# A change to a kernel

A Trainium2 kernel in raw Bass for eight cores. Each change is traced through the code before it is run; then its result is given, and at the end why.

## The reference

~~~python
import jax, jax.numpy as jnp
from jax import lax
D_MODEL = 1024
BATCH = 2
SEQ = 16384
DEPTH = 4
N_MIXERS = 2
N_A = (DEPTH + 1) // 2
N_B = DEPTH // 2
CONV_WIDTH = 31
CONV_INNER = D_MODEL
POOL_INNER = D_MODEL
POOL_WINDOWS = (2, 4, 8, 16)
POOL_GROUPS = len(POOL_WINDOWS)
POOL_GC = POOL_INNER // POOL_GROUPS
RMS_EPS = 1e-6
LN_EPS = 1e-5
def rmsnorm(x, g):
    xf = x.astype(jnp.float32)
    y = xf * lax.rsqrt(jnp.mean(xf * xf, axis=-1, keepdims=True) + RMS_EPS)
    return (y * g.astype(jnp.float32)).astype(x.dtype)
def layernorm(x, g, b):
    xf = x.astype(jnp.float32)
    mu = jnp.mean(xf, axis=-1, keepdims=True)
    var = jnp.mean(jnp.square(xf - mu), axis=-1, keepdims=True)
    y = (xf - mu) * lax.rsqrt(var + LN_EPS)
    return (y * g.astype(jnp.float32) + b.astype(jnp.float32)).astype(x.dtype)
def conformer_conv_branch(h, w_in, dw, dw_b, ln_g, ln_b, w_out):
    p = jnp.einsum('bsd,de->bse', h, w_in)
    a, b, z = jnp.split(p, 3, axis=-1)
    u = a * jax.nn.sigmoid(b)
    u = lax.conv_general_dilated(
        u, dw[:, None, :].astype(u.dtype), window_strides=(1,),
        padding=[(CONV_WIDTH - 1, 0)],
        dimension_numbers=('NWC', 'WIO', 'NWC'),
        feature_group_count=CONV_INNER) + dw_b
    u = layernorm(u, ln_g, ln_b)
    u = jax.nn.silu(u) * jax.nn.silu(z)
    return jnp.einsum('bse,ed->bsd', u, w_out)
def multiscale_pool_branch(h, w_in, w_grp, b_grp, scale, w_out):
    p = jnp.einsum('bsd,de->bse', h, w_in)
    u, z = jnp.split(p, 2, axis=-1)
    S = u.shape[1]
    uf = u.astype(jnp.float32)
    cs = jnp.pad(jnp.cumsum(uf, axis=1), ((0, 0), (1, 0), (0, 0)))
    pos = jnp.arange(S, dtype=jnp.int32) + 1
    outs = []
    for g, w in enumerate(POOL_WINDOWS):
        sl = slice(g * POOL_GC, (g + 1) * POOL_GC)
        csg = cs[:, :, sl]
        upper = csg[:, 1:]
        lower = jnp.pad(csg[:, :S + 1 - w], ((0, 0), (w - 1, 0), (0, 0)))
        count = jnp.minimum(pos, w).astype(jnp.float32)[None, :, None]
        d = (upper - lower) / count - uf[:, :, sl]
        outs.append(jnp.einsum('bsc,cd->bsd', d.astype(u.dtype), w_grp[g]))
    y = (jnp.concatenate(outs, axis=-1) + b_grp) * scale
    y = y * jax.nn.silu(z)
    return jnp.einsum('bse,ed->bsd', y, w_out)
def setup_inputs(seed: int = 0) -> dict:
    key = jax.random.key(seed)
    ks = jax.random.split(key, 16)
    D, EA, EB = D_MODEL, CONV_INNER, POOL_INNER
    nrm = jax.random.normal
    f32 = jnp.float32
    return {
        "x": nrm(ks[0], (BATCH, SEQ, D), f32),
        "norm_g": 1.0 + 0.05 * nrm(ks[1], (DEPTH, D), f32),
        "final_g": 1.0 + 0.05 * nrm(ks[2], (D,), f32),
        "conv_w_in": nrm(ks[3], (N_A, D, 3 * EA), f32) * D ** -0.5,
        "conv_dw": nrm(ks[4], (N_A, CONV_WIDTH, EA), f32) * CONV_WIDTH ** -0.5,
        "conv_dw_b": 0.02 * nrm(ks[5], (N_A, EA), f32),
        "conv_ln_g": 1.0 + 0.05 * nrm(ks[6], (N_A, EA), f32),
        "conv_ln_b": 0.02 * nrm(ks[7], (N_A, EA), f32),
        "conv_w_out": nrm(ks[8], (N_A, EA, D), f32) * EA ** -0.5,
        "pool_w_in": nrm(ks[9], (N_B, D, 2 * EB), f32) * D ** -0.5,
        "pool_w_grp": nrm(ks[10], (N_B, POOL_GROUPS, POOL_GC, POOL_GC), f32) * POOL_GC ** -0.5,
        "pool_b_grp": 0.02 * nrm(ks[11], (N_B, EB), f32),
        "pool_scale": 1.0 + 0.1 * nrm(ks[12], (N_B, EB), f32),
        "pool_w_out": nrm(ks[13], (N_B, EB, D), f32) * EB ** -0.5,
    }
def reference(x, norm_g, final_g, conv_w_in, conv_dw, conv_dw_b, conv_ln_g,
              conv_ln_b, conv_w_out, pool_w_in, pool_w_grp, pool_b_grp,
              pool_scale, pool_w_out):
    h = x
    for i in range(DEPTH):
        hn = rmsnorm(h, norm_g[i])
        j = i // N_MIXERS
        if i % N_MIXERS == 0:
            y = conformer_conv_branch(hn, conv_w_in[j], conv_dw[j], conv_dw_b[j],
                                      conv_ln_g[j], conv_ln_b[j], conv_w_out[j])
        else:
            y = multiscale_pool_branch(hn, pool_w_in[j], pool_w_grp[j], pool_b_grp[j],
                                       pool_scale[j], pool_w_out[j])
        h = h + y
    return rmsnorm(h, final_g)
~~~

## The kernel

This version passes the check below. Parts that the changes do not touch are left out, as marked.

~~~python
import numpy as np
import concourse.bass as bass
import concourse.mybir as mybir
from concourse.bass_utils import run_bass_kernel_spmd
from contextlib import ExitStack
F32 = mybir.dt.float32
BF16 = mybir.dt.bfloat16
ALU = mybir.AluOpType
AF = mybir.ActivationFunctionType
NCORES = 8
D = 1024
NQ = 8
SEQ = 16384
TOK_PER_CORE = 4096
HALO = 128
# ... lines 16 to 18 left out
NT = 3
P = 8
S = 176
TT = P * S
S0 = (0, 64, 128)
LEN = (64, 64, 48)
N = (512, 512, 384)
XOFF = (0, 4096, 8192)
# ... lines 27 to 29 left out
HC = 4
US = S + HC
NLAY = 4
NG = NLAY * NT
# ... lines 34 to 50 left out
def layer(g):
    return g // NLAY, g % NLAY, (g % NLAY) // 2
def is_conv(g):
    return (g % NLAY) % 2 == 0
def conv_no(g):
    return 2 * (g // NLAY) + (g % NLAY) // 2
RING = []
PLACE = {}
EVICT = {}
# ... lines 60 to 116 left out
SKIP_AB = {0: 32, 2: 80}
SKIP_ZO = {0: 64, 1: 80, 2: 112, 3: 128}
def lo(g, c):
    return SKIP_AB.get(g, 0) if c == 0 else 0
def zo(g, c):
    return SKIP_ZO.get(g, 0) if c == 0 else 0
def wab(g, c):
    return N[c] - lo(g, c)
def wzo(g, c):
    return N[c] - zo(g, c)
def zs(g):
    return SKIP_ZO.get(g, 0) // P
def lo_rms(t, L, c):
    if L == 4:
        return HALO if t == 0 and c == 0 else 0
    return lo(4 * t + L, c)
RMS = []
for _t in range(NT):
    if _t == 0:
        RMS += [(0, 0, c) for c in range(3)]
    RMS += [(_t, L, c) for L in range(1, 4) for c in range(3)]
    if _t + 1 < NT:
        RMS += [(_t + 1, 0, c) for c in range(3)]
# ... lines 140 to 145 stand in the diff
    nc = bass.Bass("TRN2", target_bir_lowering=False, dynamic_dma_scratch_size=8192)
    x_d = nc.dram_tensor("x", [128, NT, 8 * TT], F32, kind="ExternalInput").ap()
    w_d = nc.dram_tensor("w", [NW, 128, 1024], F32, kind="ExternalInput").ap()
# ... lines 149 to 152 left out
    out_d = nc.dram_tensor("out", [128, NT, 8 * TT], F32, kind="ExternalOutput").ap()
    vd = nc.dram_tensor("vd", [8, 8, 128, S], BF16, kind="Internal").ap()
    lnd = nc.dram_tensor("lnd", [2 * TT], F32, kind="Internal").ap()
    wps = nc.dram_tensor("wps", [2, 8, 128, 2, 512], BF16, kind="Internal").ap()
    with ExitStack() as es:
# ... lines 158 to 161 left out
        x_sb = [sb(f"x{c}", [128, NQ, N[c]], F32) for c in range(3)]
        slot = [sb(f"slot{i}", [128, NQ, 512], BF16) for i in range(4)]
        vreg = sb("vreg", [128, 8 * TT], BF16)
        creg = sb("creg", [128, 32 * US + 24 * S], BF16)
# ... lines 166 to 170 left out
        rbreg = sb("rb", [128, 2 * TT + 2 * S], F32)
        band = [sb(f"band{i}", [128, 8 * NJ * 8], F32) for i in range(3)]
        hist = [sb(f"hist{j}", [128, NQ, P, HC], BF16) for j in range(2)]
        prevT = [sb(f"prevT{j}", [128, D], BF16) for j in range(2)]
        prm = sb("prm_sb", [128, NPRM], F32)
        PM = sb("PM", [128, 13, 128], BF16)
# ... lines 177 to 180 left out
        ps = [es.enter_context(nc.psum_tensor(f"ps{i}", [128, 512], F32)) for i in range(8)]
        v_ch = vreg[:].rearrange("r (q p s) -> r q p s", q=NQ, p=P)
        uT = vreg[:].rearrange("r (b c) -> r b c", b=NB)
        def part(reg, a, n, k):
            return reg[:, a:a + n * k].rearrange("r (k n) -> r k n", k=k)
        u_sb = [part(creg, i * 8 * US, US, P) for i in range(2)]
        uph = [part(creg, (2 + i) * 8 * US, US, 8) for i in range(2)]
# ... lines 188 to 193 stand in the diff
        s2 = sq[:, 1, 0:2 * S].bitcast(F32)
        xp = [creg[:, 0:8192].bitcast(F32).rearrange("r (k n) -> r k n", k=NQ),
              cwreg[:, 0:8192].bitcast(F32).rearrange("r (k n) -> r k n", k=NQ),
              part(rbreg, 0, 384, NQ)]
        stage = slot[3][:].rearrange("r k n -> r (k n)").rearrange("r (i h c) -> r i h c", i=4, h=2)
        m_rms, m_p, m_conv, m_stat, m_pool = map(sem, ("m_rms", "m_p", "m_conv", "m_stat", "m_pool"))
        a_sq, a_lg, a_r, a_tanh, a_sz, a_uT, a_vsq, a_mu2, a_lnl, a_lnr, a_y, a_hi, a_ho = map(
            sem, ("a_sq", "a_lg", "a_r", "a_tanh", "a_sz", "a_uT", "a_vsq", "a_mu2", "a_lnl", "a_lnr", "a_y", "a_hi", "a_ho"))
        v_bs, v_hn, v_fin, v_u, v_ph, v_fold, v_var, v_nmr, v_n1, v_n2, v_gate, v_pg, v_add, v_x = map(
            sem, ("v_bs", "v_hn", "v_fin", "v_u", "v_ph", "v_fold", "v_var", "v_nmr", "v_n1", "v_n2", "v_gate", "v_pg",
# ... lines 204 to 209 left out
        d_x = [[sem(f"d_x{c}_{i}") for i in range(2)] for c in range(3)]
        d_o = [sem(f"d_o{c}") for c in range(3)]
        d_uph = [sem(f"d_uph{i}") for i in range(2)]
        d_vw = [sem(f"d_vw{i}") for i in range(2)]
        d_v = [sem(f"d_v{i}") for i in range(8)]
        d_xp = [sem(f"d_xp{c}") for c in range(3)]
        d_band = [sem(f"d_band{i}") for i in range(3)]
        d_prev = [sem(f"d_prev{j}") for j in range(2)]
# ... lines 218 to 221 left out
        def hn(g, c):
            return slot[(2 * g + c) % 4][:, :, 0:N[c]]
        def sz(g, c):
            return slot[(2 * g + c + 3) % 4][:, :, 0:N[c]]
        def ph(ap):
            return ap.rearrange("r (p s) -> r p s", p=P)
        def phases(ap):
            return ap.rearrange("r (s p) -> r p s", p=P)
        def intime(ap):
            return ap.rearrange("r (p s) -> r s p", p=P)
        def half(n):
            return tmp[n // 2 % 2][:, n % 2, :]
        def vv(g, e, c):
            return v_ch[:, e, :, S0[c] + zo(g, c) // P:S0[c] + LEN[c]]
        def vv2(g, e, c):
            return v_ch[:, e:e + 2, :, S0[c] + zo(g, c) // P:S0[c] + LEN[c]]
        def row2(g, i, c):
            r = rb[c][:, i, :].rearrange("r (p s) -> r p s", p=P)[:, :, zo(g, c) // P:]
# ... lines 240 to 245 stand in the diff
                if n >= 4:
                    kind, count = RING[n - 4]
# ... lines 248 to 254 left out
            def rms(t, L, c):
                n = rms_no(t, L, c)
                if n:
                    q.wait_ge(a_lg, n)
                if L % 2 == 1 and c == 0:
                    q.wait_ge(v_nmr, conv_no(4 * t + L - 1) + 1)
                q.wait_ge(a_sq, 8 * n + 8)
                a = lo_rms(t, L, c)
                for k in range(NQ):
                    mm = q.matmul(out=ps[7][:, a:N[c]], lhsT=ones[:], rhs=sq[:, k, a:N[c]],
                                  start=(k == 0), stop=(k == NQ - 1))
                mm.then_inc(m_rms, 1)
            def proj_ab(g, e, c):
                for part in range(2):
# ... lines 269 to 271 left out
                    for k in range(NQ):
                        if e == 0 and part == 0:
                            q.wait_ge(v_hn, hn_no(g, c) + k + 1)
                        mm = q.matmul(out=o[:, 0:wab(g, c)], lhsT=wr[:, w, k * 128:k * 128 + 128],
                                      rhs=hn(g, c)[:, k, lo(g, c):], start=(k == 0), stop=(k == NQ - 1))
                    mm.then_inc(m_p, 1)
            def conv(g, e):
# ... lines 279 to 282 left out
                q.wait_ge(d_uph[w], 128 * (4 * n + e // 2 + 1))
                a = zs(g)
                for h in range(4):
# ... lines 286 to 288 left out
                    if m >= 3:
                        q.wait_ge(v_ph, m - 2)
                    for gr in (2 * h, 2 * h + 1):
                        for i in range(NJ):
                            mm = q.matmul(out=ps[4 + m % 3][:, (gr % 2) * S + a:(gr % 2) * S + S],
# ... lines 294 to 296 left out
                    mm.then_inc(m_conv, 1)
            def stat(g, e):
# ... lines 299 to 306 left out
                for gr in range(8):
# ... lines 308 to 310 left out
                    mm = q.matmul(out=ps[7][:, S + a:2 * S], lhsT=PM[:, 12, :], rhs=sqph[:, gr, a:], start=False,
                                  stop=end, skip_group_check=True)
                mm.then_inc(m_stat, 1)
            def fold(j, k, h):
# ... lines 315 to 318 left out
                for gi in (2 * h, 2 * h + 1):
                    for kk in range(2):
                        mm = q.matmul(out=o[:, (gi % 2) * 256:(gi % 2) * 256 + 256],
# ... lines 322 to 325 left out
                mm.then_inc(m_p, 1)
            def proj_z(g, c, e):
# ... lines 328 to 330 left out
                for k in range(NQ):
                    mm = q.matmul(out=o[:, 0:wzo(g, c)], lhsT=wr[:, w, k * 128:k * 128 + 128],
                                  rhs=hn(g, c)[:, k, zo(g, c):], start=(k == 0), stop=(k == NQ - 1))
                mm.then_inc(m_p, 1)
            def proj_u(g, h, b):
# ... lines 336 to 340 left out
                for k in range(NQ):
                    if h == 0 and i == 0:
                        q.wait_ge(v_hn, hn_no(g, c) + k + 1)
                    w = wslot(g, "U", 4 * h + k // 2)
                    mm = q.matmul(out=o[:, :], lhsT=hn(g, c)[:, k, 128 * i:128 * i + 128],
                                  rhs=wr[:, w, (k % 2) * 512:(k % 2) * 512 + 512], start=(k == 0), stop=(k == NQ - 1))
                mm.then_inc(m_p, 1)
            def pool(g, c, e):
                t, L, j = layer(g)
                n = conv_no(g - 1)
                m = 24 * n + 8 * c + e
                if c == 0 and e == 0:
                    q.wait_ge(d_pm, 16)
                    q.wait_ge(v_ph, 32 * (n + 1))
                    q.wait_ge(a_uT, 22 * (n + 1))
                    if t:
                        q.wait_ge(d_prev[j], 16 * t)
# ... lines 358 to 360 left out
                for i in range(z // 128, LEN[c] // 16):
                    b = BLK.index((c, i))
# ... lines 363 to 375 stand in the diff
                    weights(g, "O", e)
                o, w = free_bank("o", g, c, e), wslot(g, "O", e)
                n = conv_no(g) if is_conv(g) else conv_no(g - 1)
                for k in range(NQ):
                    if e == 0:
                        if is_conv(g):
# ... lines 382 to 384 left out
                    rhs = vv(g, k, c) if is_conv(g) else sz(g, c)[:, k, 0:wzo(g, c)]
                    mm = q.matmul(out=o[:, 0:wzo(g, c)], lhsT=wr[:, w, k * 128:k * 128 + 128], rhs=rhs,
                                  start=(k == 0), stop=(k == NQ - 1))
                mm.then_inc(m_p, 1)
            q.wait_ge(g_const, 1)
            for g in range(NG):
                t, L, j = layer(g)
                if is_conv(g):
                    if g == 0:
                        rms(0, 0, 0)
# ... lines 395 to 403 stand in the diff
                    for e in range(2, NQ):
                        for c in range(3):
# ... lines 406 to 423 left out
                else:
                    for h in range(2):
                        for b in range(NB):
                            proj_u(g, h, b)
                            if h == 0 and b == 1:
                                rms(t, L, 2)
                    for c in range(3):
                        for e in range(NQ):
                            proj_z(g, c, e)
                            pool(g, c, e)
                            if L == 3 and t + 1 < NT:
                                if (c, e) == (1, 0):
                                    rms(t + 1, 0, 0)
                                if (c, e) == (2, 2):
                                    rms(t + 1, 0, 1)
# ... lines 439 to 447 stand in the diff
            def square_x(t, L, c, e):
                n, a = rms_no(t, L, c), lo_rms(t, L, c)
                if e == 0 and n:
                    q.wait_ge(m_rms, n)
                xk = x_sb[c]
                if L:
                    q.wait_ge(v_x, 24 * (4 * t + L - 1) + 8 * c + e + 1)
                elif t:
                    xk = xp[c]
                    q.wait_ge(d_xp[c], 16 * t)
                elif e % 4 == 0:
                    q.wait_ge(d_x[c][e // 4], 16)
                q.activation(out=sq[:, e, a:N[c]], in_=xk[:, e, a:], func=AF.Square).then_inc(a_sq, 1)
            def root(t, L, c):
                n, a = rms_no(t, L, c), lo_rms(t, L, c)
                q.wait_ge(m_rms, n + 1)
                if n >= 2:
                    tt, ll, cc = RMS[n - 2]
                    if ll < 4:
                        q.wait_ge(v_hn, hn_no(4 * tt + ll, cc) + 8)
                    else:
                        q.wait_ge(v_fin, 24 * tt + 8 * cc + 8)
                r = rr[n % 2][:, a:N[c]]
                q.activation(out=r, in_=ps[7][:, a:N[c]], func=AF.Ln, bias=epsr[:, 0:1], scale=1.0).then_inc(a_lg, 1)
                q.wait_ge(a_lg, n + 1)
                q.activation(out=r, in_=r, func=AF.Exp, bias=zero1[:, 0:1], scale=-0.5).then_inc(a_r, 1)
            def tanh_b(g, e, c):
                n, m = EVICT[("b", g, e, c)], wab(g, c)
                q.wait_ge(m_p, PLACE[("b", g, e, c)] + 1)
                if n > 4:
                    q.wait_ge(v_u, n - 4)
# ... lines 479 to 495 stand in the diff
                        q.wait_ge(d_st[i], 32 * (g // 2 + 1))
                q.wait_ge(m_p, PLACE[("z", g, c, e)] + 1)
                m = wzo(g, c)
                o, z = sz(g, c)[:, e, 0:m], bank("z", g, c, e)[:, 0:m]
                if is_conv(g):
                    o, z = ph(o), phases(z)
                q.activation(out=o, in_=z, func=AF.Silu).then_inc(a_sz, 1)
            def square_v(g, e):
                n = 8 * conv_no(g) + e
                q.wait_ge(v_ph, 4 * n + 4)
# ... lines 506 to 511 stand in the diff
                q.activation(out=s1[:, a:], in_=ps[7][:, a:S], func=AF.Square).then_inc(a_mu2, 1)
                q.wait_ge(v_var, n + 1)
# ... lines 514 to 519 left out
            def silu_v(g, c, e):
                j = layer(g)[2]
                m = 12 * conv_no(g) + 4 * c + e // 2
                q.wait_ge(v_n2, m + 1)
                q.activation(out=vv(g, e, c), in_=ph(tmp[m % 2][:, e % 2, 0:wzo(g, c)]), func=AF.Silu,
                             bias=pcol(P_LNB + j * 8 + e), scale=pcol(P_LNG + j * 8 + e)).then_inc(a_y, 1)
            def copy_u(g, h, b):
                q.wait_ge(m_p, PLACE[("u", g, h, b)] + 1)
                q.activation(out=uT[:, b, h * 512:h * 512 + 512], in_=bank("u", g, h, b)[:, :],
                             func=AF.Copy).then_inc(a_uT, 1)
            q.wait_ge(g_const, 1)
            q.wait_ge(d_prm, 16)
            for g in range(NG):
                t, L, j = layer(g)
                ahead = L == 3 and t + 1 < NT
                if g == 0:
                    for e in range(NQ):
                        square_x(0, 0, 0, e)
                    root(0, 0, 0)
                    for e in range(NQ):
                        square_x(0, 0, 1, e)
# ... lines 541 to 555 stand in the diff
                    for e in range(2, NQ):
                        if e == 2:
                            history_out(g, 0)
                        for c in range(3):
                            if c == 1:
                                history_out(g, e - 1)
# ... lines 562 to 568 stand in the diff
                        for e in range(NQ):
# ... lines 570 to 579 stand in the diff
                    for e in range(0, NQ, 2):
                        square_x(t, L + 1, 0, e)
                        square_x(t, L + 1, 0, e + 1)
# ... lines 583 to 586 left out
                else:
                    for h in range(2):
                        for b in range(NB):
                            copy_u(g, h, b)
                            if h == 0 and b == 1:
                                root(t, L, 2)
                    for c in range(3):
                        for e in range(NQ):
                            silu_z(g, c, e)
                            if ahead:
                                i = 8 * c + e
                                if i < 8:
                                    square_x(t + 1, 0, 0, i)
                                if i == 9:
                                    root(t + 1, 0, 0)
                                if 10 <= i < 18:
                                    square_x(t + 1, 0, 1, i - 10)
# ... lines 604 to 613 left out
                for c in range(1, 3):
# ... lines 615 to 618 left out
                    if c == 2 and ahead:
                        root(t, L + 1, 1)
            root(NT - 1, 4, 2)
        def vector_program(q):
            def norm(g, c, ks=range(NQ)):
                t, L, _ = layer(g)
                n, a = rms_no(t, L, c), lo(g, c)
                for k in ks:
                    if k == 0:
                        q.wait_ge(a_r, n + 1)
                    xk = xp[c] if L == 0 and t else x_sb[c]
                    q.scalar_tensor_tensor(out=hn(g, c)[:, k, a:], in0=xk[:, k, a:], scalar=pcol(P_GAIN + L * 8 + k),
                                           in1=rr[n % 2][:, a:N[c]], op0=ALU.mult, op1=ALU.mult).then_inc(v_hn, 1)
            def final(t, c, ks=range(NQ)):
                n, a = rms_no(t, 4, c), lo_rms(t, 4, c)
                for k in ks:
                    if k == 0:
                        q.wait_ge(a_r, n + 1)
                    xk = x_sb[c][:, k, a:]
                    q.scalar_tensor_tensor(out=xk, in0=xk, scalar=pcol(P_GAIN + 32 + k), in1=rr[n % 2][:, a:N[c]],
                                           op0=ALU.mult, op1=ALU.mult).then_inc(v_fin, 1)
            def next_norm(t, L, c, ks):
                if L == 3:
                    final(t, c, ks)
# ... lines 643 to 655 stand in the diff
            def evict_v(g, e):
                j, n, w, a = layer(g)[2], conv_no(g), e % 2, zs(g)
                if 8 * n + e >= 2:
                    q.wait_ge(m_stat, 8 * n + e - 1)
                    q.wait_ge(d_vw[w], 16 * (4 * n + e // 2))
                for h in range(4):
# ... lines 662 to 664 left out
                    q.tensor_tensor(out=vph[w][:, 2 * h:2 * h + 2, a:],
                                    in0=ps[4 + m % 3][:, 0:2 * S].rearrange("r (g s) -> r g s", g=2)[:, :, a:],
                                    in1=prm[:, c0:c0 + 2].unsqueeze(2).to_broadcast([128, 2, S - a]),
                                    op=ALU.add).then_inc(v_ph, 1)
# ... lines 669 to 676 left out
            def ln_var(g):
                n, a = conv_no(g), zs(g)
# ... lines 679 to 684 left out
            def shift(g, c, e):
                m = 12 * conv_no(g) + 4 * c + e // 2
                if e == 0:
                    q.wait_ge(d_ln[c], 16 * (conv_no(g) + 1))
                if c == 0:
                    q.wait_ge(d_v[e], 16 * (conv_no(g) + 1))
                    q.wait_ge(d_v[e + 1], 16 * (conv_no(g) + 1))
# ... lines 692 to 696 left out
                q.tensor_tensor(out=t4, in0=t4, in1=row2(g, 1, c), op=ALU.add).then_inc(v_n2, 1)
            def gate(g, c, e):
                m = 12 * conv_no(g) + 4 * c + e // 2
                q.wait_ge(a_y, 2 * m + 2)
                q.wait_ge(a_sz, EVICT[("z", g, c, e + 1)])
# ... lines 702 to 704 left out
            def pool_gate(g, c, e):
                j, m = layer(g)[2], 24 * conv_no(g - 1) + 8 * c + e
                q.wait_ge(m_pool, m + 1)
                q.wait_ge(a_sz, EVICT[("z", g, c, e)])
# ... lines 709 to 712 left out
            def add(g, c, e):
                z = zo(g, c)
                q.wait_ge(m_p, PLACE[("o", g, c, e)] + 1)
                if g % NLAY == 0 and g and e % 4 == 0:
                    q.wait_ge(d_x[c][e // 4], 16 * (g // NLAY + 1))
                o = bank("o", g, c, e)[:, 0:wzo(g, c)]
                xe = x_sb[c][:, e, z:]
                if is_conv(g):
                    xt = xe.rearrange("r (s p) -> r s p", p=P)
# ... lines 722 to 724 left out
                if z and z < HALO:
                    ins.then_inc(v_add, 1)
                    q.wait_ge(v_add, 8 * g + e + 1)
                    xh = x_sb[0][:, e, z:HALO]
# ... lines 729 to 735 left out
            for g in range(NG):
                t, L, j = layer(g)
                if is_conv(g):
                    if g == 0:
# ... lines 740 to 750 stand in the diff
                                final(t - 1, 1, range(4 * c, 4 * c + 4))
                            elif L == 0 and g and (c, e) in ((1, 1), (2, 0)):
                                final(t - 1, 2, range(4 * c - 4, 4 * c))
                            elif L and c == 0 and e == 1:
                                norm(g, 2, range(0, 4))
                            elif L and c == 1 and e == 0:
                                norm(g, 2, range(4, 8))
# ... lines 758 to 798 left out
        def gpsimd_program(q):
            def load(*key):
                n = PIECE[key]
                (src, i), place = PIECES[n][0], None
                if n >= NS:
                    q.wait_ge(m_p, PIECES[n - NS][1] + 1)
                if src == "w":
                    piece = w_d[i]
                else:
                    j, i = i
                    if key[0] < NLAY:
                        for k in range(4):
                            q.wait_ge(d_st[k], 32 * (j + 1))
                    piece = wps[j, i].rearrange("r k c -> r (k c)")
                q.dma_start(out=wr[:, n % NS, :], in_=piece).then_inc(d_w[n % NS], 16)
            def build(n, e):
                for h in range(2):
                    if 8 * n + e >= 2:
                        q.wait_ge(m_conv, 4 * (8 * n + e - 2) + 2 * h + 2)
                    if h == 0:
                        q.wait_ge(d_band[(8 * n + e) % 3], 16 * ((8 * n + e) // 3 + 1))
                    half_band = band[(8 * n + e) % 3][:, h * 4 * NJ * 8:(h + 1) * 4 * NJ * 8]
                    q.tensor_tensor(out=cw[2 * (e % 2) + h].rearrange("r g (c i) -> r g c i", i=P),
                                    in0=half_band.rearrange("r (g i) -> r g i", i=P).unsqueeze(2)
                                    .to_broadcast([128, 4 * NJ, 16, P]),
                                    in1=prm[:, P_DELTA:P_DELTA + 128].rearrange("r (c i) -> r c i", i=P).unsqueeze(1)
                                    .to_broadcast([128, 4 * NJ, 16, P]),
                                    op=ALU.mult).then_inc(g_cw, 1)
            def load_ab(g, e):
                load(g, "A", e, 0)
                load(g, "A", e, 1)
            load_ab(0, 0)
            q.memset(ones[:], 1.0 / D)
            q.memset(epsr[:], RMS_EPS)
            q.memset(zero1[:], 0.0)
# ... lines 834 to 840 stand in the diff
            q.wait_ge(d_x[0][1], 16)
            load_ab(0, 1)
            q.wait_ge(d_x[1][1], 16)
            load_ab(0, 2)
            load_ab(0, 3)
            q.dma_start(out=PM[:].rearrange("r a b -> r (a b)"), in_=pm_d[:]).then_inc(d_pm, 16)
            for g in range(NG):
                t, L, j = layer(g)
                more = g + 1 < NG
                if is_conv(g):
                    n = conv_no(g)
                    if g in (0, 2):
                        for i in range(8):
                            load(g, "F", i)
                        if g == 0:
                            q.wait_ge(v_hn, 8)
                            build(0, 0)
                        load(g, "F", 8)
                        load(g, "F", 9)
                        if g == 0:
                            q.wait_ge(v_hn, 24)
                            build(0, 1)
                        load_ab(g, 4)
                        load_ab(g, 5)
                        build(n, 2)
                        load_ab(g, 6)
# ... lines 867 to 883 stand in the diff
                            load_ab(g, 5)
                            q.wait_ge(v_hn, hn_no(g, 2) + 8)
                            q.wait_ge(v_fin, 24 * t)
                            build(n, 0)
                            build(n, 1)
# ... lines 889 to 893 left out
                        for e in range(4):
                            load(g, "Z", e)
                        for e in range(2, NQ):
                            for i in (2 * e, 2 * e + 1):
                                load(g, "ZO"[i // 8], i % 8)
                            build(n, e)
                    for i in range(8):
                        load(g + 1, "U", i)
                    for e in range(NQ):
                        load(g + 1, "Z", e)
                else:
                    n = conv_no(g - 1) + 1
                    if L == 1:
                        q.wait_ge(v_hn, hn_no(g, 2) + 8)
                        build(n, 0)
                        build(n, 1)
                    for e in range(NQ):
                        load(g, "O", e)
                    if more:
# ... lines 913 to 934 stand in the diff
                    q.wait_ge(g_cw, 2 * (m - 2))
                q.dma_start(out=band[m % 3][:], in_=band_d[n % 2, e]).then_inc(d_band[m % 3], 16)
            def shuffle_u(g, e):
                n, w = conv_no(g), e % 2
                if 8 * n + e >= 2:
                    q.wait_ge(m_conv, 4 * (8 * n + e - 1))
# ... lines 941 to 964 stand in the diff
                q.wait_ge(a_lnr, n + 1)
                off = [2 * P * S0[c] for c in range(3)]
                for c in range(3):
                    q.dma_start(out=lnd[off[c]:off[c] + 2 * N[c]].rearrange("(i p s) -> p i s", i=2, p=P),
                                in_=rst[0:8, :, S0[c]:S0[c] + LEN[c]]).then_inc(d_lnw[c], 16)
                q.wait_ge(v_n2, 12 * n)
                if n < 2:
                    q.wait_ge(v_fold, 16 * (n + 1))
                for c in range(3):
                    q.wait_ge(d_lnw[c], 16 * (n + 1))
                    q.dma_start(out=rb[c][:].rearrange("r i n -> r (i n)"),
                                in_=lnd[off[c]:off[c] + 2 * N[c]].partition_broadcast(128)).then_inc(d_ln[c], 16)
            def scale_rows(j):
                if j:
                    q.wait_ge(v_n2, 12)
                q.dma_start(out=rb[0][:].rearrange("r i n -> r (i n)"), in_=scr_d[j]).then_inc(d_sc, 16)
            def fold_out(j, k):
# ... lines 982 to 993 stand in the diff
            for g in range(NG):
                t, L, j = layer(g)
                if is_conv(g):
                    n = conv_no(g)
                    shuffle_u(g, 0)
                    shuffle_u(g, 1)
                    for e in range(2, NQ):
                        if e < 7:
                            load_band(n, e + 1)
                        if g in (0, 2) and e in (4, 5):
# ... lines 1004 to 1024 stand in the diff
                    if g == 1:
                        scale_rows(1)
                    if g + 1 < NG:
                        for e in range(3):
                            load_band(n, e)
                    if L == 3 and t + 1 < NT:
                        for e in range(6, 8):
                            q.wait_ge(d_v[e], 16 * n)
                        q.wait_ge(a_ho, 8 * n)
# ... lines 1034 to 1036 left out
                        prefetch_x(t + 1, 1)
                        q.wait_ge(v_n2, 12 * n)
                        prefetch_x(t + 1, 2)
# ... lines 1040 to 1051 stand in the diff
                q.wait_ge(d_prev[j], 16 * NT)
        with nc.Block() as block:
            @block.tensor
# ... lines 1055 to 1069 left out
def _prep_core_inputs(c, x, common):
    b, s0 = c // 4, (c % 4) * TOK_PER_CORE
    xc = np.zeros((NT * TT, D), np.float32)
# ... lines 1073 to 1159 left out
~~~

## The check

Each version is built for the chip and then run in the instruction-level simulator with its race detector on. The run must end, and the outputs must be finite and agree with the reference within bounds. A version can fail by a data race, a semaphore race, a deadlock, NaN or inf, wrong values, a read of memory that it has not written, or a refusal by the build. The simulator fills memory that was never written with NaN and refuses most reads of bytes that still belong to an earlier tile.

## Change 1, to the kernel above

~~~diff
--- before.py
+++ after.py
@@ -140,6 +140,11 @@
     RMS += [(_t, 4, c) for c in range(3)]
 def rms_no(t, L, c):
     return RMS.index((t, L, c))
+U_BUF = (0, 1, 2, 0, 1, 0, 1, 0)
+U_OLD = (7, 6, 2, 0, 1, 3, 4, 5)
+def u_old(n, e):
+    old = U_OLD[e]
+    return 8 * (n - (old >= e)) + old + 1
 def hn_no(g, c):
     return 8 * (3 * g + c)
 def build_program():
@@ -188,6 +193,7 @@
         vph = [part(creg, 32 * US + i * 8 * S, S, 8) for i in range(2)]
         sqph = part(creg, 32 * US + 16 * S, S, 8)
         cw = [part(cwreg, i * 4 * NJ * 128, 128, 4 * NJ) for i in range(4)]
+        u_sb.append(rbreg[:, 1024:1024 + 4 * US].bitcast(BF16).rearrange("r (p s) -> r p s", p=P))
         rb = [part(rbreg, 2 * P * S0[c], N[c], 2) for c in range(3)]
         rst = part(rbreg, 2 * TT, S, 2)
         s1 = sq[:, 0, 0:2 * S].bitcast(F32)
@@ -240,6 +246,19 @@
             return r.unsqueeze(1).to_broadcast([128, 2, P, wzo(g, c) // P])
         def bank(kind, *key):
             return ps[PLACE[(kind,) + key] % 4]
+        def load_x(q, t, c, i):
+            if t:
+                q.wait_ge(d_o[c], 32 * t)
+            a = SKIP_AB[0] if t == 0 and c == 0 else 0
+            src = x_d[:, t, XOFF[c]:XOFF[c] + 8 * N[c]].rearrange("r (k n) -> r k n", k=NQ)
+            q.dma_start(out=x_sb[c][:, 4 * i:4 * i + 4, a:],
+                        in_=src[:, 4 * i:4 * i + 4, a:]).then_inc(d_x[c][i], 16)
+        def store_x(q, t, c, i):
+            q.wait_ge(v_fin, 24 * t + 8 * c + 4 * i + 4)
+            a = HALO if t == 0 and c == 0 else 0
+            dst = out_d[:, t, XOFF[c]:XOFF[c] + 8 * N[c]].rearrange("r (k n) -> r k n", k=NQ)
+            q.dma_start(out=dst[:, 4 * i:4 * i + 4, a:],
+                        in_=x_sb[c][:, 4 * i:4 * i + 4, a:]).then_inc(d_o[c], 16)
         def tensor_program(q):
             def free_bank(kind, *key):
                 n = PLACE[(kind,) + key]
@@ -363,13 +382,13 @@
                     a = max(z - 128 * i, 0)
                     o = ps[4 + m % 3][:, 128 * i + a - z:128 * i + 128 - z]
                     kind = 2 if t == 0 and b == 1 else 0
-                    left = b > 0 or t > 0
+                    left = (b > 0 or t > 0) and a < 16
                     mm = q.matmul(out=o, lhsT=uT[:, b, e * 128:e * 128 + 128], rhs=PM[:, 4 * kind + e // 2, a:],
                                   start=True, stop=not left)
                     if left:
                         lt = uT[:, b - 1, :] if b else prevT[j][:, :]
-                        mm = q.matmul(out=o, lhsT=lt[:, e * 128:e * 128 + 128], rhs=PM[:, 4 + e // 2, a:],
-                                      start=False, stop=True)
+                        mm = q.matmul(out=o[:, 0:16 - a], lhsT=lt[:, e * 128:e * 128 + 128],
+                                      rhs=PM[:, 4 + e // 2, a:16], start=False, stop=True)
                 mm.then_inc(m_pool, 1)
             def proj_o(g, c, e):
                 if c == 0:
@@ -395,9 +414,9 @@
                     for c in range(3):
                         for e in range(2):
                             proj_ab(g, e, c)
-                            if g == 0 and c == 0:
-                                rms(0, 0, 1 + e)
-                            elif L == 0 and c == 0 and e == 1:
+                            if g == 0 and (c, e) in ((0, 0), (1, 0)):
+                                rms(0, 0, 1 + c)
+                            elif L == 0 and t and c == 0 and e == 1:
                                 rms(t - 1, 4, 2)
                             elif L and c == 0 and e == 0:
                                 rms(t, L, 2)
@@ -439,9 +458,9 @@
                 for c in range(3):
                     for e in range(NQ):
                         proj_o(g, c, e)
-                        if L == 3 and t + 1 < NT and (c, e) == (0, 3):
+                        if L == 3 and t + 1 < NT and (c, e) == (0, 5):
                             rms(t + 1, 0, 2)
-                        if c and e == (3 if L == 3 and t + 1 < NT else 1):
+                        if c and e == (3 if L == 3 and t + 1 < NT else 2 if c == 1 and is_conv(g) else 1):
                             rms(t, L + 1, c - 1)
             rms(NT - 1, 4, 2)
         def scalar_program(q):
@@ -479,17 +498,22 @@
                 q.activation(out=ph(half(n)[:, 0:m]), in_=phases(bank("b", g, e, c)[:, 0:m]), func=AF.Tanh,
                              scale=0.5).then_inc(a_tanh, 1)
             def history_in(g, e):
-                n, w, j = conv_no(g), e % 2, layer(g)[2]
+                n, j = conv_no(g), layer(g)[2]
                 if layer(g)[1] == 0 and g and e == 0:
                     q.wait_ge(v_hn, hn_no(g, 0) + 8)
-                if 4 * n + e // 2:
-                    q.wait_ge(d_uph[w], 128 * (4 * n + e // 2))
-                    q.wait_ge(a_ho, max(8 * n + e - 1, 0) if 8 * n + e >= 2 else 0)
-                q.activation(out=u_sb[w][:, :, 0:HC], in_=hist[j][:, e, :, :], func=AF.Copy).then_inc(a_hi, 1)
+                if layer(g)[1] == 0 and g and e == 2:
+                    q.wait_ge(v_hn, hn_no(g, 2) + 8)
+                if n and e == 2:
+                    q.wait_ge(v_n2, 12 * n)
+                m = u_old(n, e)
+                if m > 0:
+                    q.wait_ge(d_uph[(m - 1) % 2], 128 * ((m - 1) // 2 + 1))
+                    q.wait_ge(a_ho, m)
+                q.activation(out=u_sb[U_BUF[e]][:, :, 0:HC], in_=hist[j][:, e, :, :], func=AF.Copy).then_inc(a_hi, 1)
             def history_out(g, e):
-                w, j = e % 2, layer(g)[2]
+                j = layer(g)[2]
                 q.wait_ge(v_u, EVICT[("a", g, e, 2)])
-                q.activation(out=hist[j][:, e, :, :], in_=u_sb[w][:, :, S:S + HC], func=AF.Copy).then_inc(a_ho, 1)
+                q.activation(out=hist[j][:, e, :, :], in_=u_sb[U_BUF[e]][:, :, S:S + HC], func=AF.Copy).then_inc(a_ho, 1)
             def silu_z(g, c, e):
                 if g in (0, 2) and c == 0 and e == 0:
                     for i in range(4):
@@ -506,6 +530,23 @@
                 q.wait_ge(m_stat, n)
                 a = zs(g)
                 q.activation(out=sqph[:, :, a:], in_=vph[e % 2][:, :, a:], func=AF.Square).then_inc(a_vsq, 1)
+            def v_out(g, e):
+                n, w, a = conv_no(g), e % 2, zs(g)
+                q.wait_ge(v_ph, 4 * (8 * n + e) + 4)
+                q.dma_start(out=vd[e].rearrange("g r s -> r g s")[:, :, a:],
+                            in_=vph[w][:, :, a:]).then_inc(d_vw[w], 16)
+            def v_in(g, e):
+                n, w, a = conv_no(g), e % 2, zs(g)
+                q.wait_ge(d_vw[w], 16 * (4 * n + e // 2 + 1))
+                if e == 0 and g:
+                    t, L, j = layer(g)
+                    q.wait_ge(m_pool, 24 * n)
+                    if L == 0:
+                        q.wait_ge(d_prev[1], 16 * t)
+                    else:
+                        q.wait_ge(d_prev[0], 16 * (t + 1))
+                q.dma_start(out=v_ch[:, e, :, a:],
+                            in_=vd[e].rearrange("g (c p) s -> (g c) p s", p=P)[:, :, a:]).then_inc(d_v[e], 16)
             def ln_root(g):
                 n, a = conv_no(g), zs(g)
                 q.wait_ge(m_stat, 8 * n + 8)
@@ -541,15 +582,17 @@
                 if is_conv(g):
                     history_in(g, 0)
                     history_in(g, 1)
+                    if g == 0:
+                        root(0, 0, 1)
                     for c in range(3):
                         for e in range(2):
                             tanh_b(g, e, c)
-                            if g == 0 and c == 0:
-                                root(0, 0, 1 + e)
-                                if e == 0:
-                                    for k in range(NQ):
-                                        square_x(0, 0, 2, k)
-                            elif L == 0 and c == 0 and e == 1:
+                            if g == 0 and (c, e) == (0, 0):
+                                for k in range(NQ):
+                                    square_x(0, 0, 2, k)
+                            elif g == 0 and (c, e) == (0, 1):
+                                root(0, 0, 2)
+                            elif L == 0 and t and c == 0 and e == 1:
                                 root(t - 1, 4, 2)
                             elif L and c == 0 and e == 0:
                                 root(t, L, 2)
@@ -562,7 +605,13 @@
                             if c == 0:
                                 history_in(g, e)
                             tanh_b(g, e, c)
+                            if c == 1:
+                                if e >= 3:
+                                    v_in(g, e - 3)
+                                if L == 0 and t:
+                                    store_x(q, t - 1, (e - 2) // 2, e % 2)
                         square_v(g, e - 2)
+                        v_out(g, e - 2)
                     history_out(g, 7)
                     ys = [(c, e) for c in range(3) for e in range(NQ)]
                     for c in range(3):
@@ -570,10 +619,18 @@
                             silu_z(g, c, e)
                             if c == 0 and e == 0:
                                 square_v(g, 6)
+                                v_out(g, 6)
+                                v_in(g, 5)
                             if c == 0 and e == 1:
                                 square_v(g, 7)
+                                v_out(g, 7)
                             if c == 0 and e == 3:
                                 ln_root(g)
+                                v_in(g, 6)
+                                v_in(g, 7)
+                            i = 8 * c + e - 12
+                            if L == 0 and t and i >= 0 and i % 2 == 0:
+                                load_x(q, t, i // 4, i // 2 % 2)
                             if 8 * c + e >= 11:
                                 silu_v(g, *ys[8 * c + e - 11])
                     silu_v(g, 1, 5)
@@ -643,13 +700,13 @@
                 else:
                     norm(4 * t + L + 1, c, ks)
             def make_u(g, e, c):
-                n, w, m = EVICT[("b", g, e, c)], e % 2, 8 * conv_no(g) + e
+                n, m = EVICT[("b", g, e, c)], u_old(conv_no(g), e)
                 width = wab(g, c)
-                if c == 0 and m >= 2:
-                    q.wait_ge(d_uph[w], 128 * (m // 2))
-                    q.wait_ge(a_ho, m - 1)
+                if c == 0 and m > 0:
+                    q.wait_ge(d_uph[(m - 1) % 2], 128 * ((m - 1) // 2 + 1))
+                    q.wait_ge(a_ho, m)
                 q.wait_ge(a_tanh, n)
-                q.scalar_tensor_tensor(out=u_sb[w][:, :, HC + S0[c] + lo(g, c) // P:HC + S0[c] + LEN[c]],
+                q.scalar_tensor_tensor(out=u_sb[U_BUF[e]][:, :, HC + S0[c] + lo(g, c) // P:HC + S0[c] + LEN[c]],
                                        in0=ph(half(n)[:, 0:width]), scalar=1.0,
                                        in1=phases(bank("a", g, e, c)[:, 0:width]), op0=ALU.add,
                                        op1=ALU.mult).then_inc(v_u, 1)
@@ -740,11 +797,15 @@
                         norm(g, 0)
                     elif L == 0:
                         final(t - 1, 0, range(0, 5))
+                    if g == 0:
+                        norm(g, 1, range(0, 2))
                     for c in range(3):
                         for e in range(2):
                             make_u(g, e, c)
-                            if g == 0 and c == 0:
-                                norm(g, 1 + e)
+                            if g == 0 and (c, e) == (0, 0):
+                                norm(g, 1, range(2, 8))
+                            elif g == 0 and (c, e) == (1, 0):
+                                norm(g, 2)
                             elif L == 0 and g and c == 0 and e == 0:
                                 final(t - 1, 0, range(5, 8))
                             elif L == 0 and g and (c, e) in ((0, 1), (1, 0)):
@@ -834,7 +895,7 @@
             for j in range(2):
                 q.memset(hist[j][:], 0.0)
             q.memset(x_sb[0][:, :, 0:SKIP_AB[0]], 0.0)
-            for i in range(2):
+            for i in range(3):
                 q.memset(u_sb[i][:, :, HC:HC + SKIP_AB[0] // P], 0.0)
             q.memset(rst, 0.0).then_inc(g_const, 1)
             q.wait_ge(d_prm, 16)
@@ -867,17 +928,17 @@
                         build(n, 3)
                         build(n, 4)
                         load_ab(g, 7)
+                        load(g, "Z", 0)
+                        load(g, "Z", 1)
+                        build(n, 5)
+                        for e in range(2, 5):
+                            load(g, "Z", e)
+                        build(n, 6)
+                        for e in range(5, 8):
+                            load(g, "Z", e)
+                        build(n, 7)
                         for e in range(NQ):
-                            load(g, "Z", e)
-                        build(n, 5)
-                        for e in range(4):
                             load(g, "O", e)
-                        build(n, 6)
-                        load(g, "O", 4)
-                        load(g, "O", 5)
-                        build(n, 7)
-                        load(g, "O", 6)
-                        load(g, "O", 7)
                     else:
                         if L == 0:
                             load_ab(g, 4)
@@ -913,22 +974,9 @@
                         for e in range(4):
                             load_ab(g + 1, e)
         def sync_program(q):
-            def load_x(t, c, i):
-                if t:
-                    q.wait_ge(d_o[c], 32 * t)
-                a = SKIP_AB[0] if t == 0 and c == 0 else 0
-                src = x_d[:, t, XOFF[c]:XOFF[c] + 8 * N[c]].rearrange("r (k n) -> r k n", k=NQ)
-                q.dma_start(out=x_sb[c][:, 4 * i:4 * i + 4, a:],
-                            in_=src[:, 4 * i:4 * i + 4, a:]).then_inc(d_x[c][i], 16)
             def prefetch_x(t, c):
                 q.dma_start(out=xp[c].rearrange("r k n -> r (k n)"),
                             in_=x_d[:, t, XOFF[c]:XOFF[c] + 8 * N[c]]).then_inc(d_xp[c], 16)
-            def store_x(t, c, i):
-                q.wait_ge(v_fin, 24 * t + 8 * c + 4 * i + 4)
-                a = HALO if t == 0 and c == 0 else 0
-                dst = out_d[:, t, XOFF[c]:XOFF[c] + 8 * N[c]].rearrange("r (k n) -> r k n", k=NQ)
-                q.dma_start(out=dst[:, 4 * i:4 * i + 4, a:],
-                            in_=x_sb[c][:, 4 * i:4 * i + 4, a:]).then_inc(d_o[c], 16)
             def load_band(n, e):
                 m = 8 * n + e
                 if m >= 3:
@@ -941,24 +989,7 @@
                 q.wait_ge(a_hi, 8 * n + e + 1)
                 q.wait_ge(v_u, EVICT[("a", g, e, 2)])
                 for gr in range(8):
-                    q.dma_start(out=uph[w][:, gr, :], in_=u_sb[w][16 * gr:16 * gr + 16, :, :]).then_inc(d_uph[w], 16)
-            def v_out(g, e):
-                n, w, a = conv_no(g), e % 2, zs(g)
-                q.wait_ge(v_ph, 4 * (8 * n + e) + 4)
-                q.dma_start(out=vd[e].rearrange("g r s -> r g s")[:, :, a:],
-                            in_=vph[w][:, :, a:]).then_inc(d_vw[w], 16)
-            def v_in(g, e):
-                n, w, a = conv_no(g), e % 2, zs(g)
-                q.wait_ge(d_vw[w], 16 * (4 * n + e // 2 + 1))
-                if e == 0 and g:
-                    t, L, j = layer(g)
-                    q.wait_ge(m_pool, 24 * n)
-                    if L == 0:
-                        q.wait_ge(d_prev[1], 16 * t)
-                    else:
-                        q.wait_ge(d_prev[0], 16 * (t + 1))
-                q.dma_start(out=v_ch[:, e, :, a:],
-                            in_=vd[e].rearrange("g (c p) s -> (g c) p s", p=P)[:, :, a:]).then_inc(d_v[e], 16)
+                    q.dma_start(out=uph[w][:, gr, :], in_=u_sb[U_BUF[e]][16 * gr:16 * gr + 16, :, :]).then_inc(d_uph[w], 16)
             def ln_rows(g):
                 n = conv_no(g)
                 q.wait_ge(v_nmr, n + 1)
@@ -982,12 +1013,10 @@
                 q.wait_ge(v_fold, 2 * (8 * j + k) + 2)
                 q.dma_start(out=wps[j, k // 2::4, :, k % 2, :].rearrange("h r c -> r h c"),
                             in_=stage[:, (8 * j + k) % 4, :, :]).then_inc(d_st[k % 4], 16)
-            load_x(0, 0, 0)
-            load_x(0, 0, 1)
             q.dma_start(out=prm[:], in_=prm_d[:]).then_inc(d_prm, 16)
-            for c in range(1, 3):
+            for c in range(3):
                 for i in range(2):
-                    load_x(0, c, i)
+                    load_x(q, 0, c, i)
             for e in range(3):
                 load_band(0, e)
             scale_rows(0)
@@ -1004,21 +1033,6 @@
                             for k in range(4 * e - 16, 4 * e - 12):
                                 fold_out(j, k)
                         shuffle_u(g, e)
-                        if e >= 3:
-                            v_in(g, e - 3)
-                        v_out(g, e - 2)
-                        if L == 0 and t and e == 3:
-                            for c in range(1, 3):
-                                for i in range(2):
-                                    store_x(t - 1, c, i)
-                        if L == 0 and t and e >= 5:
-                            for i in range(2):
-                                load_x(t, e - 5, i)
-                    v_in(g, 5)
-                    v_out(g, 6)
-                    v_in(g, 6)
-                    v_out(g, 7)
-                    v_in(g, 7)
                     ln_rows(g)
                 else:
                     n = conv_no(g - 1) + 1
@@ -1040,12 +1054,12 @@
                     q.wait_ge(m_pool, 24 * (n - 1) + 8)
                     q.wait_ge(a_uT, 22 * n)
                     q.dma_start(out=prevT[j][:, :], in_=uT[:, NB - 1, :]).then_inc(d_prev[j], 16)
-                    if L == 3:
-                        for c in range(2 if t == NT - 1 else 1):
+                    if g == NG - 1:
+                        for c in range(2):
                             for i in range(2):
-                                store_x(t, c, i)
+                                store_x(q, t, c, i)
             for i in range(2):
-                store_x(NT - 1, 2, i)
+                store_x(q, NT - 1, 2, i)
             for c in range(3):
                 q.wait_ge(d_o[c], 32 * NT)
             for j in range(2):
~~~

### Trace

1. Hunks in order.
- Tables `U_BUF`, `U_OLD`, `u_old`.
- `u_sb[2]` placed in `rbreg`.
- `load_x`/`store_x` hoisted, taking a queue.
- `pool`: the left-block matmul is cut to 16 columns.
- Tensor: `rms(0,0,2)`, `rms(t+1,0,2)` and `rms(t,L+1,0)` move.
- Scalar: `history_in`/`history_out` use `U_BUF`; `v_out`, `v_in`, `store_x`, `load_x` now issue here; first roots reordered.
- Vector: `make_u` waits, and g=0 norms split.
- GpSimd: a third memset, and loads and builds reinterleaved.
- Sync: those DMAs removed, `prm` first, final stores only at `NG-1`.

2. Space of `u_sb[2]`. US=180, so 4·180=720 fp32 columns make 1440 bf16 = 8·180. It covers fp32 columns 1024..1743. `rb[0]` is 0..1023, `rb[1]` 1024..2047, `rb[2]` 2048..2815, `rst` from 2816, and `xp[2]` 0..3071. The buffer therefore aliases `rb[1]` and `xp[2]`, but neither `rb[0]` (the target of `scale_rows`) nor `rst`.

3. Do `U_OLD` and the counts agree? Buffers for e=0..7 are 0,1,2,0,1,0,1,0. Previous owners are 7,6,2 of the previous conv, then 0,1,3,4,5, which is the table. `u_old(1,0)`=8·0+8=8; the wait is `d_uph[1]` ≥ 128·4, and shuffle 7 is the fourth on w=1 at 8·16 each. `u_old(1,2)`=3 waits `d_uph[0]` ≥ 256, shuffle 2. `u_old(n,5)`=8n+4 waits for shuffle 3. `a_ho` ≥ m matches because history_out runs in order 0..7. On the scalar queue, `history_in(g,5)` needs history_out 3, issued at e=4, c=1; `history_in(g,3)` needs history_out 0, issued at e=2. No self-wait arises.

4. Could `history_in(g,2)` or `make_u(g,2,c)` overwrite live `rb[1]` or `xp[2]`? Scalar has `if n and e == 2: q.wait_ge(v_n2, 12 * n)`, so every earlier `shift` has read `rb`. For L=0 after g=0, `q.wait_ge(v_hn, hn_no(g, 2) + 8)` covers the norm reading `xp[2]`. `make_u` lacks both waits, but it waits `a_tanh`, and Scalar issues that tanh after `history_in(g,2)`, which has passed them. The DMAs that wrote these bytes had been waited for before those reads. Ordered.

5. The reverse: may `ln_rows` write `rb[1]` while `u_sb[2]` is read? It waits `a_lnr` n+1. `ln_root` follows history_out 7 on Scalar and waits `m_stat` 8n+8, hence all convs, each of which waits its `d_uph`. Both readers are over. `prefetch_x(t+1,2)` waits `v_n2` 12n, later still.

6. Are all columns defined? At g=0, c=0 skips 32 tokens = 4 columns, which `for i in range(3)` zeroes. At g=2, 80 tokens = 10 columns keep `rb[1]` bytes, where the old buffers kept old u values. Read as bf16 those may be any pattern, and the shuffle copies them. Output starts at column 112/8=14; 30 taps back is token 82, column 10, the first one written; HC=4 gives the same reach. The rhs slice is left out, but g=0 has the same geometry (8−4=4). From g=4 nothing is skipped. The junk is moved but not multiplied.

7. Pool. The widest window is 16, so only output columns 0..14 need the previous block; `a:16` covers them. For g=1, a=80 is met only at b=0 with t=0, which has no left part in either version. The matmul with `start=True` sets the bits on all columns, and the second adds on `o[:, 0:16 - a]`, widths equal. Its `stop=True` covers fewer columns than the start; the Trainium skill says last_mm has no observable effect. What the builder makes of a narrower stop is not shown.

8. g=0 start. Scalar: root 0, squares c=1, root(0,0,1), which needs `m_rms` 2, issued after proj_ab(0,0,0); that needs only norm c=0 and loaded weights. Vector: norm(0), norm(1, 0..1) after `a_r` 2, make_u(0,0,0) after tanh 1, norm(1, 2..7). Tensor's proj_ab(0,0,1) then completes and issues `rms(0,0,2)`; Scalar's squares c=2 were issued after tanh 1. root(0,0,2) precedes the tanh of (1,0), then norm 2 precedes c=2 projections. Every wait meets an earlier producer. For g=0 the old `L == 0` branch is now guarded by `t`, so t−1 stays nonnegative.

9. `v_out`/`v_in` on Scalar. `v_out(e)` follows `square_v(e)`, which has the same `v_ph` wait. Can this starve `evict_v(e+2)` on `d_vw`? That evict already waits `m_stat`, which needs `square_v(e)`, the instruction just before the DMA. No new cycle. `v_in` is called for 0..4 in the loop, 5 at silu (0,0), 6 and 7 at (0,3); each waits for the matching `v_out`. `v_in(0)` keeps its `m_pool` and `d_prev` waits, and later ones follow on the queue. `shift` still waits `d_v`. The creg prefetch waits `d_v[6]` and `d_v[7]`, each issued after its `d_vw` wait, so both `vph` halves are free.

10. `store_x` at c=1, e=2..7 yields c=0,0,1,1,2,2 and i=0,1. All finals of t−1 stand in the e<2 phase, so `v_fin` is reachable. `load_x` at i=0,2,...,10 yields (0,0),(0,1),(1,0),(1,1),(2,0),(2,1), waits `d_o[c]` ≥ 32t, and comes before the adds that wait `d_x`. Last trip: Sync stores c=0,1 at `g == NG - 1`, then c=2, reaching 32·NT. Earlier tiles are stored by Scalar only. Neither is doubled or missing.

11. GpSimd: within g=0 and 2 the load sequence stays F, A, Z, O; only builds move earlier among loads. build(5) needs conv(3) and build(7) needs conv(5). Can a build hold a load that its conv needs? All A and F pieces precede build(5), so no.

12. Moved rms. `rms(t+1,0,2)` after proj_o (0,5) needs four-bank reuse, hence adds (0,0) and (0,1). Vector's position for that norm is left out, so this cannot be settled. `rms(t,L+1,0)` after (1,2) needs add (0,6), while its own squares need add (0,7): harmless. RMS order is kept: (0,5) precedes (1,3).

13. Forecast: no fault follows from the printed lines. The riskiest new access is e=2's write into `rb[1]`/`xp[2]`, closed by `q.wait_ge(v_n2, 12 * n)` and the `v_hn` wait. Residual risk is the later `rms` against unseen Vector order (a hang) and the narrower stop. A pass is expected.

Verdict before the run: it passes the check (chance of passing: 77 in 100).

### Result

The version produced NaN or inf.

~~~text
NonfiniteError: rb has 16 nan elements, 0.06944444444444445%
~~~

## Trying a fix

The message reports 16 NaN elements, 0.0694% of 23040 = 16·8·180. That is one shuffle_u DMA read of 16 partitions of u_sb[2], the only u buffer inside rb. At g=2, e=2, history_in writes columns 0..3 and make_u starts at HC + 80/8 = 14, so columns 4..13 keep the fp32 bytes of rb[1]. A low half read as bf16 can be a NaN, and ln_rows broadcasts the row to every partition: likely one position, 16 times. Step 6 saw these bytes but allowed their copy. `u_sb.append(...)` set it off; the memset serves only g=0. A repair can clear these columns after the last shift and before the shuffle. Vector fits: `gate`'s `a_y` waits, behind `silu_v`'s `v_n2` waits, have shown it those reads complete, and its later v_u counts release the shuffle. No other skipped layer uses this buffer.

~~~diff
--- before.py
+++ after.py
@@ -706,4 +706,6 @@
                     q.wait_ge(d_uph[(m - 1) % 2], 128 * ((m - 1) // 2 + 1))
                     q.wait_ge(a_ho, m)
+                if g and c == 0 and U_BUF[e] == 2 and lo(g, c):
+                    q.memset(u_sb[2][:, :, HC:HC + lo(g, c) // P], 0.0)
                 q.wait_ge(a_tanh, n)
                 q.scalar_tensor_tensor(out=u_sb[U_BUF[e]][:, :, HC + S0[c] + lo(g, c) // P:HC + S0[c] + LEN[c]],
~~~

The memset runs once, at g=2, e=2, c=0, on columns 4..13, beside make_u from 14 and history_in on 0..3. It adds no count or space. It follows the d_uph and a_ho waits, and the earlier shift reads are covered by `gate`'s `a_y` waits. The shuffle waits for the final v_u of e=2, a later Vector instruction. Left are faults after g=2 that the stop hid: a race or a hang around the tile change. Chance of passing: 83 in 100.

The patched version passed the check.

The pass confirms that clearing columns 4 to 13 at g=2 is enough; the patched version was not run on a chip. The bytes copied are now zeros, so the check no longer meets a NaN. By the layout no product uses them, so the patch only quiets the check and repairs no wrong result that a chip would give; the rhs slice on which this rests is left out. It adds one Vector memset and no wait, and keeps the whole change. "No other skipped layer uses this buffer" is false: g=0 skips 32 tokens and uses it at e=2, where the startup memset covers it. The printed code shows no second place to mend.

## Why change 1 failed

The check fails a version on NaN or inf, and the message shows that this covers an on-chip buffer. In the passing kernel both u buffers lay in `creg`, and the skipped columns held zeros or old finite u.

A chip would likely be unharmed: 14 is the lowest column read, by the `US = S + HC` layout, though the rhs slice is not printed.

The trace in hindsight. Step 6 reached the right bytes and dismissed them: "Read as bf16 those may be any pattern, and the shuffle copies them" and then "The junk is moved but not multiplied." It asked only whether the product could see the bytes, and not whether the copy itself would be checked.

The printed code was enough to name the risk, so step 13's "no fault follows from the printed lines" is false. `ln_rows` fills `rb[1]` with fp32, `u_sb[2]` is a `bitcast(BF16)` of it, and `lo` leaves 10 columns × 8 phases, 80 bf16 per partition, half of them fp32 low halves. A low half with all exponent bits set is NaN or inf.

The arithmetic of step 6 (token 82, column 10) and the space sums of step 2 recount correctly. The second thoughts in steps 7 and 12 did not cause this failure, and the patched version passes with those lines kept.

To carry over. When a buffer is moved onto memory that also holds other data, such as bf16 onto fp32, whose bits can read as NaN in the new dtype, list the columns no write covers on each trip. A copy of them can meet a NaN that the check reports, even if no later arithmetic uses it.
